# A change to a kernel

A Trainium2 kernel in raw Bass. Each change is traced through the code before it is run; then its result is given, and at the end why.

## The inputs

From the reference program:

~~~python
D_MODEL = 1024
BATCH = 1
SEQ = 512
DEPTH = 1
DEC_BATCH = 1
DEC_SEQ = 64
PAST_LEN = 512
CHUNK = 64
Q_BLOCK = 128
RMS_EPS = 1e-6
SUBLN_EPS = 1e-5
ROPE_THETA = 10000.0
DA_HEADS = 8
DA_DK = 64
DA_DV = 2 * DA_DK
DA_QK_WIDTH = DA_HEADS * 2 * DA_DK
DA_V_WIDTH = DA_HEADS * DA_DV
RG_WIDTH = D_MODEL
RG_BLOCKS = 16
RG_BW = RG_WIDTH // RG_BLOCKS
RG_C = 8.0
CONV_W = 4
N_BRANCH = 2
IN_COLS = 2 * DA_QK_WIDTH + DA_V_WIDTH + 2 * RG_WIDTH + N_BRANCH * D_MODEL
SPLIT_AT = (DA_QK_WIDTH, 2 * DA_QK_WIDTH, 2 * DA_QK_WIDTH + DA_V_WIDTH,
            2 * DA_QK_WIDTH + DA_V_WIDTH + RG_WIDTH, 2 * DA_QK_WIDTH + DA_V_WIDTH + 2 * RG_WIDTH)
MEM_LEN = 256
CA_HEADS = 4
CA_DH = D_MODEL // CA_HEADS
PK_HEADS = 8
PK_DQ = 256
PK_DHALF = PK_DQ // 2
PK_NKEYS = 128
PK_EXPERTS = PK_NKEYS * PK_NKEYS
PK_TOPK = 16
PEER_BLOCK = 256
kernel_name = "hybrid_diffattn_rglru_peer_stream_step"
~~~

The reference program's inputs, by name, type and shape:

~~~text
x_prompt: float32 [1, 512, 1024]
x_sample: float32 [1, 64, 1024]
cache_attn_k: float32 [1, 1, 512, 16, 64]
cache_attn_v: float32 [1, 1, 512, 8, 128]
cache_mem_k: float32 [1, 1, 256, 4, 256]
cache_mem_v: float32 [1, 1, 256, 4, 256]
state_conv: float32 [1, 1, 3, 1024]
state_rglru: float32 [1, 1, 1024]
mem_prompt: float32 [1, 256, 1024]
g_mix: float32 [1, 1024]
w_in: float32 [1, 1024, 7168]
lam_q1: float32 [1, 64]
lam_k1: float32 [1, 64]
lam_q2: float32 [1, 64]
lam_k2: float32 [1, 64]
g_subln: float32 [1, 128]
conv_w: float32 [1, 4, 1024]
conv_b: float32 [1, 1024]
rg_wa: float32 [1, 16, 64, 64]
rg_ba: float32 [1, 1024]
rg_wx: float32 [1, 16, 64, 64]
rg_bx: float32 [1, 1024]
rg_lambda: float32 [1, 1024]
w_out: float32 [1, 1024, 1024]
g_cross: float32 [1, 1024]
g_mem: float32 [1, 1024]
w_cq: float32 [1, 1024, 1024]
w_ck: float32 [1, 1024, 1024]
w_cv: float32 [1, 1024, 1024]
w_co: float32 [1, 1024, 1024]
g_ffn: float32 [1, 1024]
w_pq: float32 [1, 1024, 2048]
pk_keys1: float32 [1, 8, 128, 128]
pk_keys2: float32 [1, 8, 128, 128]
peer_u: float32 [1, 16384, 1024]
peer_v: float32 [1, 16384, 1024]
g_final: float32 [1024]
~~~

## The kernel

This version passes the check below. Parts that the changes do not touch are left out, as marked.

~~~python
import math
import concourse.bass as bass
import numpy as np
from concourse import mybir
F32 = mybir.dt.float32
F32R = mybir.dt.float32r
U32 = mybir.dt.uint32
ALU = mybir.AluOpType
ACT = mybir.ActivationFunctionType
AX = mybir.AxisListType.X
P = 128
D = 1024
KT = D // P
# ... lines 14 to 25 left out
PK_HEADS, NKEYS, TOPK = 8, 128, 16
# ... lines 27 to 29 left out
BANK = 512
BANKS = 8
# ... lines 32 to 41 left out
GROUPS = NKEYS // EG
TB = 32
DENSE = 3
TD = DENSE * P
TBN = TD // TB
SLOTS = PK_HEADS * TOPK
STEPS4 = SLOTS // 2
STEPS = STEPS4 + SLOTS
# ... lines 50 to 69 stand in the diff
    def __init__(self, eng, sem):
        self.eng, self.sem, self.n, self.i, self.per = eng, sem, 0, None, 0
    def done(self, ins):
        self.n += 1
        ins.then_inc(self.sem, 1)
        self.eng.wait_ge(self.sem, self.n if self.i is None else self.i * self.per + self.n)
# ... lines 76 to 80 left out
class Turns:
    def __init__(self):
        self.n, self.i, self.per = 0, None, 0
    def take(self):
        bank, value = self.n % BANKS, self.n // BANKS + 1
        self.n += 1
        return bank, value if self.i is None else self.i * (self.per // BANKS) + value
# ... lines 88 to 92 left out
def projection_turns(turns):
    first = [turns.take() for _ in range(TILES)]
# ... lines 95 to 99 left out
    while len(turning) < TILES:
# ... lines 101 to 116 left out
def encoder_layer(nc: bass.Bass, block, a: dict, o: dict):
    base = (nc.sbuf_base + 31) // 32 * 32
    cursor = [base]
    def put(name, shape, dt=F32, at=None):
        size = int(np.prod(shape[1:])) * 4
        where = cursor[0] if at is None else at
        t = nc.alloc_sbuf_tensor_at(name, shape, dt, offset=where)
# ... lines 124 to 134 left out
    ident = put("ident", [P, P])
    gain_at = cursor[0]
    gain = put("gain", [P, D])
# ... lines 138 to 140 left out
    class Region:
        def __init__(self, start=arena):
            self.at = start
        def put(self, name, shape, dt=F32):
            size = (int(np.prod(shape[1:])) * 4 + 31) // 32 * 32
            t = nc.alloc_sbuf_tensor_at(name, shape, dt, offset=self.at)
# ... lines 147 to 149 left out
    at = 0
# ... lines 151 to 179 left out
    vtok = r.put("vtok", [P, TILES, D])
# ... lines 181 to 196 left out
    osb = r.put("osb", [P, D])
# ... lines 198 to 203 left out
    probs = [nc.alloc_sbuf_tensor_at("probs0", [P, 2, NT], F32, offset=prob_at), r.put("probs1", [P, 2, NT])]
    assert r.at <= vtok_at + (TILES - 1) * D * 4
# ... lines 206 to 208 left out
    mvt = r.put("mvt", [P, 2, MT, D])
    cp = r.put("cp", [P, 2, D])
    cpT = r.put("cpT", [P, D])
# ... lines 212 to 223 left out
    full_work = rank_work(r, "f", PK_HEADS)
    assert r.at <= wL_at
    r = Region()
    hot1 = r.put("hot1", [P, 2, 8, NKEYS])
    hot2 = r.put("hot2", [P, 2, 8, NKEYS])
# ... lines 229 to 232 left out
    after_xn = after_xres + 2 * D * 4
    r = Region(after_xn)
    pqT = r.put("pqT", [P, 2, 4, NT])
    keys = r.put("keys", [P, 2 * PK_HEADS, NKEYS])
    ssb4_at = r.at
    r = Region(after_xn)
    ring = r.put("ring", [P, RING, 2 * D])
    dots = r.put("dots", [P, STEPS])
    acted = r.put("acted", [P, STEPS])
    coef = r.put("coef", [P, STEPS])
    gates_of = r.put("gates_of", [P, STEPS])
    place_of = r.put("place_of", [P, STEPS], U32)
    assert r.at >= ssb4_at + 8192
    yg_at = r.at
    yg = r.put("yg", [P, 2, D])
    ge = r.put("ge", [P, GE_RING, TD])
    iota = r.put("iota", [P, NKEYS])
    fold = r.put("fold", [P, NS_TOK])
    chosen_at = r.at
# ... lines 252 to 258 stand in the diff
    uH = nc.alloc_sbuf_tensor_at("uH", [P, U_RING, KT, P], F32R, offset=wH_at)
    uL = nc.alloc_sbuf_tensor_at("uL", [P, U_RING, KT, P], F32R, offset=wL_at)
    vraw = nc.alloc_sbuf_tensor_at("vraw", [P, V_RING, D], F32, offset=wH_at + half_slots)
    ssb = [nc.alloc_sbuf_tensor_at(f"ssb{i}", [P, 2 * PK_HEADS, NKEYS], F32, offset=at)
           for i, at in enumerate([yg_at, *ssb_at, wL_at + half_slots, ssb4_at])]
    cst = [nc.alloc_sbuf_tensor_at(f"cst{s}", [P, NKEYS, TB], F32, offset=at + half_slots)
# ... lines 265 to 267 left out
    gf = r.put("gf", [P, GF_RING, TD])
    assert r.at <= raw_at
    x2b = [nc.alloc_sbuf_tensor_at(f"x2b{i}", [P, D], F32, offset=at) for i, at in
# ... lines 271 to 276 stand in the diff
    r_d = nc.dram_tensor("r_scratch", (KT, P, NT), F32).ap()
    x2_d = nc.dram_tensor("x2_scratch", (NT, D), F32).ap()
    ge_d = nc.dram_tensor("ge_scratch", (NKEYS, P, TD), F32).ap()
    ss_d = nc.dram_tensor("ss_scratch", (P, 2 * PK_HEADS, NKEYS), F32).ap()
    c_d = nc.dram_tensor("c_scratch", (TBN, P, NKEYS, TB), F32).ap()
    S = nc.alloc_semaphore
    raw_in = [S(f"raw_in{j}") for j in range(2)]
    high_done = S("high_done")
    w_ready = S("w_ready")
    w_free = S("w_free")
    filled = [S(f"filled{b}") for b in range(BANKS)]
    emptied = [S(f"emptied{b}") for b in range(BANKS)]
    ve_step = S("ve_step")
    names = """const_in gain_in gain_used memx_in x_in ssq_clear ssq_ready var_ready std_ready xn_ready acth_done
        out_done lamp_in sp_neg sp_exp sp_one sp_ln lam_sums lam_exp lam_ready conv_done gate_ready m_ready
        root_ready yrec_ready rot_ready rope_in sc_ready nm_ready p_ready a_ready t_ready aT_ready pv_done
        osb_ready ovar_ready ostd_ready on_ready yt_ready merged mh_done ml_done sat_in turned_used mask_in mem_in
        cs_ready cm_ready ce_ready cn_ready ct_ready cpT_ready co_ready ch_done cl_done res_ready x2_store
# ... lines 295 to 301 stand in the diff
     osb_ready, ovar_ready, ostd_ready, on_ready, yt_ready, merged, mh_done, ml_done, sat_in, turned_used, mask_in, mem_in,
     cs_ready, cm_ready, ce_ready, cn_ready, ct_ready, cpT_ready, co_ready, ch_done, cl_done, res_ready, x2_store,
# ... lines 304 to 310 stand in the diff
    sa_store = [S(f"sa_store{j}") for j in range(2)]
    r_store = [S(f"r_store{j}") for j in range(2)]
    k_store = [S(f"k_store{j}") for j in range(2)]
    c_store = [S(f"c_store{j}") for j in range(2)]
    c_in = [S(f"c_in{j}") for j in range(CG_RING)]
    ge_store = [S(f"ge_store{j}") for j in range(GE_RING)]
    ge_in = [S(f"ge_in{j}") for j in range(GE_RING)]
    u_in = [S(f"u_in{j}") for j in range(U_RING)]
    v_in = [S(f"v_in{j}") for j in range(V_RING)]
    gather_in = [S(f"gather_in{j}") for j in range(RING)]
    ss_store = [S(f"ss_store{j}") for j in range(2)]
    y_store = [S(f"y_store{j}") for j in range(2)]
# ... lines 323 to 328 left out
    def halves(b):
        return ps[:, b * BANK:(b + 2) * BANK].rearrange("p (c n) -> p c n", n=BANK)[:, :, 0:HALF]
    @block.sync
    def _(sp):
# ... lines 333 to 338 left out
        for n in range(NKEYS):
# ... lines 340 to 354 left out
        for q in range(V_RING):
            sp.wait_ge(ge_store[q], 16 * NKEYS // GE_RING)
# ... lines 357 to 360 left out
        for q in range(NKEYS - V_RING):
# ... lines 362 to 367 left out
    def _(pool):
        with pool.Fori(0, PRE_CHUNKS // 2) as i:
            for s in range(4):
# ... lines 371 to 375 left out
                pool.sem_inc(taken_up, 1)
# ... lines 377 to 388 left out
        def gather(s):
            if s >= RING:
                pool.wait_ge(acc_done, s - RING + 1)
            if s == STEPS4:
                pool.wait_ge(tile3_ready, 1)
            pool.indirect_dma_start(out=ring[:, s % RING, :], out_offset=None, in_=a["uv"],
                                    in_offset=bass.IndirectOffsetOnAxis(ap=place_of[:, s:s + 1], axis=0))\
                .then_inc(gather_in[s % RING], 16)
        def two_halves(out, of):
            for half in range(2):
                pool.dma_start(out[half * NS_TOK:(half + 1) * NS_TOK, 0:STEPS4],
                               of[0:NS_TOK, half * STEPS4:(half + 1) * STEPS4]).then_inc(picks_in, 16)
        issued = 0
        for n in range(NKEYS):
            low(n)
            if n == PICKS_AT:
                pool.wait_ge(picks_ready, 1)
                two_halves(place_of, eu)
            if n == PICKS_AT + 1:
                pool.wait_ge(ssb_ready, N_PQ * TILES)
                pool.wait_ge(picks_in, 32)
                for s in range(RING):
                    gather(s)
                issued = RING
# ... lines 413 to 419 stand in the diff
            gather(s)
    @block.tensor
    def _(pe):
# ... lines 423 to 443 left out
        def chunk(slot, groups, after=None):
# ... lines 445 to 459 left out
        def feature_chunk(slot, n_tok, n_parts, after=None):
            def make(blk, part):
# ... lines 462 to 466 left out
                return (lambda b: bank(b, n_tok)), terms
            chunk(slot, [make(blk, part) for blk in range(4) for part in range(n_parts)], after)
        def token_group(slot, i, rows, t0):
# ... lines 470 to 473 left out
            return (lambda b: bank(b, CHUNK, rows)), terms
# ... lines 475 to 477 left out
        def turn_tile(i, first, rows):
            pe.wait_ge(xn_ready, first + i + 1)
            for half in range(2):
                b, value = turns.take()
                pe.wait_ge(emptied[b], value)
                for k in range(4):
                    src = xn[0:rows[i], (first + i) % 2, (half * 4 + k) * P:(half * 4 + k + 1) * P]
                    mm = pe.transpose(ps[:, b * BANK + k * rows[i]:b * BANK + (k + 1) * rows[i]], src,
                                      ident[0:rows[i], 0:rows[i]])
# ... lines 487 to 663 left out
        def cross_scores(i):
# ... lines 665 to 667 left out
            for h in range(CA_HEADS):
                out = ps[0:rows, 2 * (i % 2) * BANK + h * MEM:2 * (i % 2) * BANK + (h + 1) * MEM]
                mm = fill(out, [(qcT[:, 2 * h + k, T0[i]:T0[i] + rows], mkT[:, src, 2 * h + k, :]) for k in range(2)])
            mm.then_inc(cs_ready, 1)
        def cross_rest(i):
# ... lines 673 to 676 left out
            for m in range(2 * CA_HEADS):
                b = 4 + m // 4
                mm = pe.transpose(ps[:, b * BANK + (m % 4) * rows:b * BANK + (m % 4 + 1) * rows],
                                  cp[0:rows, i % 2, m * P:(m + 1) * P], ident[0:rows, 0:rows])
# ... lines 681 to 686 left out
            for blk in range(KT):
                h = blk // 2
                out = ps[:, (6 + blk // 4) * BANK + (blk % 4) * rows:(6 + blk // 4) * BANK + (blk % 4 + 1) * rows]
# ... lines 690 to 700 left out
        def scores_of(c):
# ... lines 702 to 705 left out
            for i in SCORED:
                b, value = turns.take()
                pe.wait_ge(emptied[b], value)
                for s in range(4):
                    mm = pe.matmul(ps[0:ROWS[i], b * BANK + s * P:b * BANK + (s + 1) * P],
# ... lines 711 to 719 left out
        def up(n, between):
# ... lines 721 to 724 left out
            for k in range(KT):
                h, l = uH[:, n % U_RING, k, :], uL[:, n % U_RING, k, :]
                for w, (lhs, rhs) in enumerate(((h, actH[:, k, 0:TD]), (h, actL[:, k, 0:TD]), (l, actH[:, k, 0:TD]))):
                    mm = pe.matmul(bank(b, TD), lhs, rhs, start=k == 0 and w == 0, stop=k == KT - 1 and w == 2)
                if k == KT // 2 - 1:
                    between(2 * n)
            mm.then_inc(u_done, 1)
            between(2 * n + 1)
        def turn_choices():
# ... lines 734 to 749 stand in the diff
        def gates_behind(h):
            if h == 2 * TURN_AT + 1:
                turn_choices()
            if h == 2 * HOT_AT - 1:
                pe.wait_ge(chT_copied, DENSE)
            for g in range(HOTS):
                if hot_place(g) == h:
                    c_tokens(g)
        for n in range(NKEYS):
            up(n, gates_behind)
        def down(q):
# ... lines 761 to 766 stand in the diff
                                   start=q == 0, stop=q == NKEYS - 1)
            mm.then_inc(d_done, 1)
        pe.wait_ge(c_copied, 2 * HOTS)
        for q in range(NKEYS):
            down(q)
        pe.wait_ge(acc_done, STEPS)
        pe.wait_ge(fold_ready, 1)
        pe.wait_ge(ge_ready, NKEYS)
        for half in range(2):
            mm = pe.matmul(bank(6 + half, CHUNK, NS_TOK), fold[:, :], yg[:, 0, half * CHUNK:(half + 1) * CHUNK],
# ... lines 777 to 779 left out
    def _(act):
# ... lines 781 to 785 left out
        def skip(n):
            for _ in range(n):
# ... lines 788 to 792 left out
        act.dma_start(ident[:, :], a["ident"]).then_inc(const_in, 16)
# ... lines 794 to 813 left out
        def high_tile(i, pair):
                for half, (b, value) in enumerate(pair):
                    act.wait_ge(filled[b], value)
                    act.activation(actH[:, half * 4:half * 4 + 4, T0[i]:T0[i] + ROWS[i]],
                                   bank(b, 4 * ROWS[i]).rearrange("p (k t) -> p k t", k=4), ACT.Copy)\
# ... lines 819 to 828 left out
        for q in range(N_CK * 4):
            b, value = wait_filled()
            act.activation(mk_sb[:, q, :], bank(b, MEM), ACT.Copy).then_inc(emptied[b], 1)
            act.wait_ge(emptied[b], value + 1)
        act.dma_start(o["mkT"].rearrange("(k p) m -> p k m", p=P), mk_sb[:, :, :]).then_inc(out_done, 16)
        for c in range(N_CV):
            for i in range(MT):
                b, value = wait_filled()
                act.activation(mv_sb[:, i, c * CHUNK:(c + 1) * CHUNK], bank(b), ACT.Copy).then_inc(emptied[b], 1)
# ... lines 838 to 846 left out
        def projections(j, s, first=False, j_old=None, stored=None):
            if not first:
                act.wait_ge(conv_done, j_old + 1)
            for part in range(2):
                b, _ = wait_filled()
                if part == 0:
                    act.activation(rxp[:, s, 3:3 + HALF], bank(b, HALF), ACT.Copy).then_inc(emptied[b], 1)
                else:
                    act.activation(rxp[:, s, 3 + HALF:3 + NP_TOK], bank(b, NP_TOK - HALF), ACT.Copy)
                    act.activation(rxp[:, s, SEG + 3:XPW], ps[:, b * BANK + NP_TOK - HALF:b * BANK + HALF],
                                   ACT.Copy).then_inc(emptied[b], 1)
# ... lines 858 to 860 left out
            for dst, func in ((gel, ACT.Gelu), (sgr, ACT.Sigmoid), (sga, ACT.Sigmoid)):
                if dst is sga and not first:
                    act.wait_ge(sa_store[s], stored)
                for part in range(2):
                    b, value = wait_filled()
                    act.activation(dst[:, s, part * HALF:(part + 1) * HALF], bank(b, HALF), func).then_inc(emptied[b], 1)
# ... lines 867 to 905 left out
        def turned(u):
# ... lines 907 to 914 left out
            b, _ = wait_filled()
# ... lines 916 to 919 left out
        for u, (kind, c, i) in enumerate(TUNITS):
            b, value = turns.take()
            if kind == "v":
                act.wait_ge(filled[b], value)
                act.activation(vtok[0:ROWS[i], i, c * CHUNK:(c + 1) * CHUNK], bank(b, CHUNK, ROWS[i]),
                               ACT.Copy).then_inc(emptied[b], 1)
# ... lines 926 to 969 left out
        def copy_turned(u):
# ... lines 971 to 976 left out
            if i < TILES - 1:
                n = P * (i + 1)
                act.activation(aT[:, u % 2, 0:n], bank(b, n), ACT.Copy).then_inc(aT_ready, 1)
            else:
                n = (PAST // P) * rows
                act.activation(aT[:, u % 2, 0:n], bank(b, n), ACT.Copy)
                act.activation(aT[0:rows, u % 2, n:n + rows], ps[0:rows, b * BANK + n:b * BANK + n + rows],
                               ACT.Copy).then_inc(aT_ready, 1)
        def copy_outputs(i):
            rows = ROWS[i]
            act.wait_ge(pv_done, HEADS * (i + 1))
            act.activation(osb[0:rows, :], ps[0:rows, 6 * BANK:8 * BANK], ACT.Copy).then_inc(osb_ready, 1)
# ... lines 989 to 992 left out
        def merged_high(i):
            act.wait_ge(merged, i + 1)
            act.activation(actH[:, :, T0[i]:T0[i] + ROWS[i]], sat[:, :, 0:ROWS[i]], ACT.Copy).then_inc(mh_done, 1)
# ... lines 996 to 1028 left out
        def norm_behind(variances):
            _, second, turning = projection_turns(turns)
# ... lines 1031 to 1052 left out
        for q in range(N_CQ * 4):
            for part in range(2):
                b, _ = wait_filled()
                act.activation(qcT[:, q, part * HALF:(part + 1) * HALF], bank(b, HALF), ACT.Copy,
                               scale=CA_DH ** -0.5).then_inc(emptied[b], 1)
        def cross_exps(i):
# ... lines 1059 to 1062 left out
            for h in range(CA_HEADS):
                c = 4 * (i % 2) + h
                at = 2 * (i % 2) * BANK + h * MEM
                ins = act.activation(cp[0:rows, i % 2, h * MEM:(h + 1) * MEM], ps[0:rows, at:at + MEM],
# ... lines 1067 to 1069 left out
        for i in range(TILES):
# ... lines 1071 to 1074 left out
            for m in range(2):
                ins = act.activation(cpT[:, m * 4 * rows:(m + 1) * 4 * rows], bank(4 + m, 4 * rows), ACT.Copy)
# ... lines 1077 to 1080 left out
            for m in range(2):
                act.activation(actH[:, 4 * m:4 * m + 4, T0[i]:T0[i] + rows],
                               bank(6 + m, 4 * rows).rearrange("p (k t) -> p k t", k=4), ACT.Copy).then_inc(ch_done, 1)
# ... lines 1084 to 1089 left out
        act.dma_start(iota[:, :], a["iota"]).then_inc(iota_in, 16)
# ... lines 1091 to 1093 left out
        def copy_scores(c):
            for i in SCORED:
                b, _ = wait_filled()
                four = slice(4 * c, 4 * c + 4)
                if i == DENSE:
# ... lines 1099 to 1103 left out
                act.activation(dst, bank(b, CHUNK, ROWS[i]).rearrange("p (s n) -> p s n", s=4), ACT.Copy)\
                   .then_inc(emptied[b], 1)
                act.wait_ge(emptied[b], _ + 1)
                act.sem_inc(ssb_ready, 1)
                if i == DENSE:
                    act.dma_start(ss_d[:, four, :], stage[:, c % 2]).then_inc(ss_store[c % 2], 16)
        for c in range(N_PQ):
            for q in range(4):
                for part in range(2):
                    b, _ = wait_filled()
                    act.activation(pqT[:, c % 2, q, part * HALF:(part + 1) * HALF], bank(b, HALF), ACT.Copy)\
# ... lines 1115 to 1117 left out
        def high(n):
# ... lines 1119 to 1121 left out
            else:
                act.wait_ge(w_free, 4 + 2 * (PRE_CHUNKS - 1))
            act.activation(uH[:, n % U_RING].rearrange("p k n -> p (k n)"), uraw[:, n % U_RING, :], ACT.Copy)\
               .then_inc(hi_done, 1)
# ... lines 1126 to 1131 stand in the diff
        act.dma_start(ssb[DENSE][:, :, :], ss_d).then_inc(ss_in, 16)
        def gelu(n):
            act.wait_ge(u_done, n + 1)
            if n >= GE_RING:
                act.wait_ge(ge_store[n % GE_RING], 16 * (n // GE_RING))
            act.activation(ge[:, n % GE_RING, :], bank(6 + n % 2, TD), ACT.Gelu).then_inc(ge_ready, 1)
            act.wait_ge(ge_ready, n + 1)
            act.dma_start(ge_d[n], ge[:, n % GE_RING, :]).then_inc(ge_store[n % GE_RING], 16)
        def exps(n, g):
            act.wait_ge(gexp_in, n)
            act.activation(g, g, ACT.Exp).then_inc(gexp_out, 1)
        def copy_choices():
# ... lines 1144 to 1150 stand in the diff
            s = tb % 2
            if g % 4 == 0 and tb >= 2:
                act.wait_ge(c_store[s], 16 * (tb // 2))
            for half in range(2):
# ... lines 1155 to 1161 stand in the diff
        def coefficient(s):
            act.wait_ge(dot_ready, s + 1)
            act.activation(acted[:, s:s + 1], dots[:, s:s + 1], ACT.Gelu).then_inc(acted_ready, 1)
            act.wait_ge(acted_ready, s + 1)
            if s == 0:
                act.wait_ge(picks_in, 64)
            if s == STEPS4:
                act.wait_ge(gates_ready, 3)
            act.activation(coef[:, s:s + 1], acted[:, s:s + 1], ACT.Copy, scale=gates_of[:, s:s + 1])\
               .then_inc(coef_ready, 1)
        for n in range(NKEYS):
            if n + 3 < NKEYS:
                high(n + 3)
# ... lines 1175 to 1184 stand in the diff
                exps(1, chosen[0:NS_TOK, DENSE, 2, :])
            if n == EXPD_AT:
                exps(1 + DENSE, chosen[:, 0:DENSE, 2, :])
            if n == TURN_AT:
# ... lines 1189 to 1197 stand in the diff
                act.wait_ge(u_done, NKEYS)
                for i in range(TILES):
                    act.dma_start(x2b[i][0:ROWS[i], :], x2_d[T0[i]:T0[i] + ROWS[i], :]).then_inc(x2_in, 16)
                act.dma_start(gain[:, :], a["gains"][4]).then_inc(gain_in, 16)
        for j, i in enumerate(LAST):
# ... lines 1203 to 1210 left out
            act.wait_ge(y_ready, j + 1)
# ... lines 1212 to 1215 left out
    def _(ve):
        turns = Turns()
        step = Steps(ve, ve_step)
# ... lines 1219 to 1222 left out
        def skip(n):
            for _ in range(n):
# ... lines 1225 to 1227 left out
        def normalise(n_tiles, src, n):
# ... lines 1229 to 1234 left out
            ve.tensor_scalar(rstd, sm["ssq"][:, 0:n_tiles], 1.0 / D, RMS_EPS, ALU.mult, ALU.add).then_inc(var_ready, 1)
# ... lines 1236 to 1254 left out
        def low_parts(tile, i, take):
            for half, (b, value) in enumerate(take):
                ve.wait_ge(acth_done, 2 * tile + half + 1)
                cut = (slice(None), slice(half * 4, half * 4 + 4), slice(T0[i], T0[i] + ROWS[i]))
                ve.tensor_tensor(actL[cut], bank(b, 4 * ROWS[i]).rearrange("p (k t) -> p k t", k=4),
# ... lines 1260 to 1268 left out
        ve.tensor_scalar(one, exp_, 1.0, None, ALU.add).then_inc(sp_one, 1)
# ... lines 1270 to 1272 left out
        step.done(ve.tensor_reduce(lamt[:, 0:1], lamp[:, 0:DK], AX, ALU.add))
        ve.tensor_reduce(lamt[:, 1:2], lamp[:, 2 * DK:3 * DK], AX, ALU.add).then_inc(lam_sums, 1)
        ve.wait_ge(sp_ln, 1)
        step.done(ve.tensor_scalar(mag, one, -1.0, None, ALU.add))
# ... lines 1277 to 1351 left out
        for u, (kind, c, i) in enumerate(TUNITS):
# ... lines 1353 to 1358 left out
            if kind != "v":
# ... lines 1360 to 1380 left out
                ve.tensor_tensor(rot[0:rows, r, :], rot1[0:rows, :], rot2[0:rows, :], ALU.add).then_inc(rot_ready, 1)
# ... lines 1382 to 1397 left out
        def combine(u):
# ... lines 1399 to 1411 left out
            ve.scalar_tensor_tensor(p1, p1, rz[:, 0:1], p2, ALU.mult, ALU.add).then_inc(a_ready, 1)
# ... lines 1413 to 1421 left out
        def merge(i):
# ... lines 1423 to 1436 left out
            ve.tensor_tensor(sat[:, :, 0:rows], sat[:, :, 0:rows], rt[:, :, 0:rows], ALU.add).then_inc(merged, 1)
# ... lines 1438 to 1456 left out
        def project_and_norm(n, variances):
# ... lines 1458 to 1461 left out
            for c, groups in enumerate((first, second)):
                for i, (b, value) in enumerate(groups):
# ... lines 1464 to 1466 left out
                    ve.tensor_tensor(part, part, bank(b, CHUNK, rows), ALU.add).then_inc(emptied[b], 1)
# ... lines 1468 to 1472 left out
                    ve.tensor_scalar(rstd, sm["ssq"][0:rows, i:i + 1], 1.0 / D, RMS_EPS, ALU.mult, ALU.add)\
# ... lines 1474 to 1487 left out
        def cross_maxima(i):
# ... lines 1489 to 1491 left out
            rows, at = ROWS[i], 2 * (i % 2) * BANK
            ve.tensor_reduce(sm["nmax"][0:rows, 4 * (i % 2):4 * (i % 2) + 4],
                             ps[0:rows, at:at + 2 * BANK].rearrange("p (h n) -> p h n", h=CA_HEADS), AX, ALU.max,
                             negate=True).then_inc(cm_ready, 1)
        def cross_low(i):
            rows = ROWS[i]
            for m in range(2):
                ve.wait_ge(ch_done, 2 * i + m + 1)
                cut = (slice(None), slice(4 * m, 4 * m + 4), slice(T0[i], T0[i] + rows))
                ve.tensor_tensor(actL[cut], bank(6 + m, 4 * rows).rearrange("p (k t) -> p k t", k=4),
                                 actH[cut].bitcast(F32), ALU.subtract).then_inc(cl_done, 1)
        cross_maxima(0)
        for i in range(TILES):
# ... lines 1505 to 1511 left out
            ve.tensor_tensor(heads, heads, rz.unsqueeze(2).broadcast_to([rows, CA_HEADS, MEM]), ALU.mult)\
# ... lines 1513 to 1520 left out
        def best_of(n, values, best_values, best_places, rows):
# ... lines 1522 to 1530 left out
            for s in range(n):
                ins = ve.max(best_values[0:rows, s, 8:16], values[0:rows, s, :])
            step.done(ins)
# ... lines 1534 to 1546 stand in the diff
        def accumulate(s):
# ... lines 1548 to 1561 stand in the diff
        def rank(i, first, n, work, between):
            rows, at = ROWS[i], min(i, DENSE)
            pick, top, topi, topf, best, besti, bestf = work
            mine = slice(first * TOPK, (first + n) * TOPK)
# ... lines 1566 to 1571 left out
            for grid, xs, ys in ((sums[0:rows, :, 0:WIDE * TOPK], slice(0, WIDE), slice(0, TOPK)),
                                 (sums[0:rows, :, WIDE * TOPK:GRID], slice(WIDE, TOPK), slice(0, NARROW))):
                shape = [rows, n, xs.stop - xs.start, ys.stop]
                ins = ve.tensor_tensor(grid.rearrange("p h (x y) -> p h x y", y=ys.stop),
                                       pairs[:, :, 0, xs].unsqueeze(3).broadcast_to(shape),
                                       pairs[:, :, 1, ys].unsqueeze(2).broadcast_to(shape), ALU.add)
# ... lines 1578 to 1586 left out
            ve.tensor_scalar(whole, p, 1.0 / TOPK, -0.5 * (TOPK - 1) / TOPK, ALU.mult, ALU.add)
            step.done(ve.tensor_scalar(other, p, 1.0 / NARROW, -0.5 * (NARROW - 1) / NARROW, ALU.mult, ALU.add))
            ve.tensor_scalar(whole, whole, ROUND, None, ALU.add)
            step.done(ve.tensor_scalar(other, other, ROUND, None, ALU.add))
            ve.tensor_scalar(whole, whole, -ROUND, None, ALU.add)
            step.done(ve.tensor_scalar(other, other, -ROUND, float(WIDE - WIDE * TOPK // NARROW), ALU.add, ALU.add))
            step.done(ve.tensor_tensor(whole, whole, other, ALU.max))
            ve.scalar_tensor_tensor(place, whole, -float(TOPK), p, ALU.mult, ALU.add)
            step.done(ve.scalar_tensor_tensor(other, whole, -float(NARROW), p, ALU.mult, ALU.add))
            step.done(ve.scalar_tensor_tensor(place, other, -float(WIDE * TOPK - WIDE * NARROW), place, ALU.add, ALU.max))
            if i == DENSE:
                ve.wait_ge(picks_in, 64)
            g = chosen[0:rows, at, 2, mine].rearrange("p (h t) -> p h t", t=TOPK)
            ins = ve.tensor_tensor(g, best[0:rows], best[0:rows, :, 0:1].broadcast_to([rows, n, TOPK]), ALU.subtract)
            if first + n == PK_HEADS:
# ... lines 1602 to 1607 left out
            for half in range(2):
                step.done(ve.tensor_tensor(flat, bestf[0:rows, half].rearrange("p h t -> p (h t)").unsqueeze(2)
                                           .broadcast_to(long), iota16[0:rows, :].unsqueeze(1).broadcast_to(long),
                                           ALU.is_equal))
                step.done(ve.tensor_tensor(hit, hit, indices[:, :, half].unsqueeze(2).broadcast_to(cube), ALU.mult))
                step.done(ve.tensor_reduce(chosen[0:rows, at, half, mine], flat, AX, ALU.add))
                between()
            between()
        def expert_places(i, out):
            rows = ROWS[i]
            first, second = (chosen[0:rows, DENSE, half, :] for half in range(2))
            step.done(ve.scalar_tensor_tensor(first, first, float(NKEYS), second, ALU.mult, ALU.add))
            step.done(ve.tensor_copy(out, first))
        def normalise_gates(i, rows, out):
            g = chosen[0:rows, i, 2, :].rearrange("p (h t) -> p h t", t=TOPK)
            total = sm["pk"][0:rows, 8:16]
            step.done(ve.tensor_reduce(total, g, AX, ALU.add))
            step.done(ve.reciprocal(total, total))
            step.done(ve.tensor_tensor(out.rearrange("p (h t) -> p h t", t=TOPK), g,
                                       total.unsqueeze(2).broadcast_to([rows, PK_HEADS, TOPK]), ALU.mult))
        ve.wait_ge(iota_in, 16)
        def rank_pair(i, c):
            ve.wait_ge(ssb_ready, c * TILES + SCORED.index(i) + 1)
            rank(i, 2 * c, 2, pair_work, nothing)
        for i, c in ((4, 0), (0, 0), (4, 1), (0, 1), (4, 2), (4, 3)):
            rank_pair(i, c)
        expert_places(4, eu[0:NS_TOK, :])
        ve.sem_inc(picks_ready, 1)
        for c in (2, 3):
            rank_pair(0, c)
# ... lines 1638 to 1665 stand in the diff
                normalise_gates(DENSE, P, gates_of[:, STEPS4:STEPS])
                ve.sem_inc(gates_ready, 2)
            if g >= 2:
# ... lines 1669 to 1680 stand in the diff
            g = q // EG
            ve.wait_ge(ge_in[q % GE_RING], 16 * (q // GE_RING + 1))
            if q % EG == 0:
                ve.wait_ge(c_in[g % CG_RING], 16 * (g // CG_RING + 1))
            if q >= GF_RING:
                ve.wait_ge(d_done, q - GF_RING + 1)
# ... lines 1687 to 1697 stand in the diff
        def add_residual(j):
            i = LAST[j]
            rows = ROWS[i]
            if i == 3:
                part = yg[:, 1, :]
            elif i == 4:
                ve.wait_ge(folded, 1)
                part = ps[0:rows, 6 * BANK:8 * BANK]
            else:
                ve.wait_ge(d_done, NKEYS)
                part = ps[:, 2 * i * BANK:(2 * i + 2) * BANK]
            ve.tensor_tensor(x2b[i][0:rows, :], x2b[i][0:rows, :], part, ALU.add).then_inc(res_ready, 1)
        add_residual(0)
        for j, i in enumerate(LAST):
# ... lines 1712 to 1716 left out
            ve.tensor_scalar(rstd, sm["ssq"][0:rows, i:i + 1], 1.0 / D, RMS_EPS, ALU.mult, ALU.add)\
# ... lines 1718 to 1720 left out
            ve.scalar_tensor_tensor(yout[0:rows, j % 2, :], x2b[i][0:rows, :], rstd, gain[0:rows, :],
                                    ALU.mult, ALU.mult).then_inc(y_ready, 1)
INPUTS = ["wts", "wu", "wv", "uv", "ident", "x", "mem", "gains", "par", "lamp", "gsub", "ropec", "ropes", "ropen", "mask", "ckT", "cv",
          "cmkT", "cmv", "keysT", "iota"]
OUTPUTS = {"y": (NT, D), "k": (NT, D), "v": (NT, D), "mkT": (D, MEM), "mv": (MEM, D), "cstate": (P, KT, 6),
           "hstate": (P, KT, 2)}
def layout(p):
    p = {name: np.asarray(value) for name, value in p.items()}
    f32 = np.float32
    def pieces(w):
        n = w.shape[1] // CHUNK
        return w.reshape(2, 4, P, n, CHUNK).transpose(3, 0, 2, 1, 4).reshape(2 * n, P, PIECE)
    w_in = p["w_in"][0]
    q, k, v, rx, rg, ga, gr = (w_in[:, c * D:(c + 1) * D] for c in range(7))
    recurrent = np.concatenate([w[:, j * P:(j + 1) * P] for j in range(N_RG) for w in (rx, rg, gr, ga)], axis=1)
    u, v_rows = p["peer_u"][0], p["peer_v"][0]
    wu = u.reshape(NKEYS, NKEYS, KT, P).transpose(1, 3, 2, 0).reshape(NKEYS, P, D)
    wv = v_rows.reshape(NKEYS, NKEYS, D).transpose(1, 0, 2)
# ... lines 1739 to 1741 left out
    def columns(x):
        return np.moveaxis(x.reshape(x.shape[:-1] + (KT, P)), (-2, -1), (0, 1))
    par = np.zeros((KT, P, PAR_N), f32)
    for at, w in ((0, p["rg_wa"][0]), (P, p["rg_wx"][0])):
# ... lines 1746 to 1748 left out
    for at, name in ((PAR_CB, "conv_b"), (PAR_BA, "rg_ba"), (PAR_BX, "rg_bx")):
# ... lines 1750 to 1753 left out
    lamp = np.concatenate([np.broadcast_to(lams, (P, 4 * DK)), p["rg_lambda"][0].reshape(KT, P).T], axis=1)
# ... lines 1755 to 1763 left out
    keys = np.stack([p["pk_keys1"][0], p["pk_keys2"][0]], axis=1).reshape(2 * PK_HEADS, NKEYS, P)
    arrays = {
        "wts": wts, "wu": wu, "wv": wv, "uv": np.concatenate([u, v_rows], axis=1), "ident": np.eye(P, dtype=f32),
        "x": np.concatenate([p["x_prompt"][0], p["x_sample"][0]]), "mem": p["mem_prompt"][0],
        "gains": np.broadcast_to(gains[:, None, :], (5, P, D)), "par": par, "lamp": lamp,
        "gsub": p["g_subln"][0][:, None], **rope, "mask": mask,
        "ckT": p["cache_attn_k"][0, 0].reshape(PAST, HEADS, P).transpose(1, 2, 0),
        "cv": p["cache_attn_v"][0, 0].reshape(PAST // P, P, D).transpose(1, 0, 2),
        "cmkT": p["cache_mem_k"][0, 0].reshape(MEM, D).T, "cmv": p["cache_mem_v"][0, 0].reshape(MEM, D),
        "keysT": keys.transpose(2, 0, 1), "iota": np.broadcast_to(np.arange(P, dtype=f32), (P, P)),
# ... lines 1774 to 1795 left out
~~~

## The check

Each version is built for the chip and then run in the instruction-level simulator with its race detector on. The run must end, and the outputs must be finite and agree with the reference within bounds. A version can fail by a data race, a semaphore race, a deadlock, NaN or inf, wrong values, a read of memory that it has not written, or a refusal by the build. The simulator fills memory that was never written with NaN and refuses most reads of bytes that still belong to an earlier tile. The race detector takes semaphore waits and drains, with what follows from them, as order. Queue order serves between TensorE's matmuls and transposes, except in the row-tile case below; on another engine it does not order a compute instruction's write after an earlier compute instruction's read, whatever the distance. It also counts as data races, when nothing orders them, two engines on one PSUM bank and 32-partition quadrant, reads included; two matmuls from different row tiles of one tiling mode into one bank and quadrant; and two Pool instructions in which different Q7 cores both read or both write the same 16 partitions, the cores being counted from each operand's start partition. A wait on an engine's compute instruction covers its earlier compute instructions. Most reads of SBUF or PSUM bytes last written under another tensor's name are refused, padding included.

## Change 1, to the kernel above

~~~diff
--- before.py
+++ after.py
@@ -50,20 +50,15 @@
 RING = 4
 U_RING = V_RING = GE_RING = GF_RING = CG_RING = 4
 HOTS = TD // 8
-PICKS_AT, GATES_AT, EXP4_AT, EXPD_AT, TURN_AT, EXP3_AT, HOT_AT, HOT_TO = 5, 13, 5, 54, 60, 78, 75, 127
-RANK_STEPS = 8
-RANKED = 3 * RANK_STEPS
-EARLY_STEPS = 64
+PICKS_AT, GATES_AT, EXP4_AT, EXPD_AT, TURN_AT, EXP3_AT, HOT_AT, HOT_TO = 5, 16, 5, 42, 48, 56, 54, 127
+EARLY_STEPS = STEPS4
+LAG = 2
 WIDE, NARROW = 4, 4
 GRID = WIDE * TOPK + (TOPK - WIDE) * NARROW
 def hot_place(g):
     return 2 * HOT_AT + g * 2 * (HOT_TO - HOT_AT) // HOTS
 def hot_of_step(s):
-    return (s - RANKED) * HOTS // (EARLY_STEPS - RANKED)
-def step_place(s):
-    if s < RANKED:
-        return 12 + int(2.5 * (s + 1))
-    return hot_place(hot_of_step(s)) // 2 if s < EARLY_STEPS else 2 * NKEYS
+    return s * HOTS // EARLY_STEPS
 NEG = -3.0e38
 ROUND = 1.5 * 2.0 ** 23
 class Steps:
@@ -252,7 +247,7 @@
     chosen = r.put("chosen", [P, DENSE + 1, 3, SLOTS])
     eu = r.put("eu", [P, SLOTS], U32)
     assert r.at <= nc.sbuf_usable_end, r.at
-    chosenT = nc.alloc_sbuf_tensor_at("chosenT", [P, 3, TD], F32, offset=chosen_at)
+    chosenT = nc.alloc_sbuf_tensor_at("chosenT", [P, 2, TD], F32, offset=chosen_at)
     iota16 = iota[:, 0:TOPK]
     stage = nc.alloc_sbuf_tensor_at("stage", [P, 2, 4, NKEYS], F32, offset=gain_at)
     uraw = nc.alloc_sbuf_tensor_at("uraw", [P, U_RING, D], F32, offset=raw_at)
@@ -271,6 +266,10 @@
            enumerate([wH_at + i * D * 4 for i in range(4)] + [wL_at])]
     yout = nc.alloc_sbuf_tensor_at("yout", [P, 2, D], F32, offset=wL_at + D * 4)
     ps = nc.alloc_psum_tensor("ps", [P, BANKS * BANK], F32)
+    iota_ps = ps[:, 6 * BANK + TD:7 * BANK]
+    gates_ps = ps[:, 3 * BANK:3 * BANK + TD]
+    yg4 = ps[:, 4 * BANK:6 * BANK]
+    C_BANKS = 3
     def bank(b, n=BANK, rows=P):
         return ps[0:rows, b * BANK:b * BANK + n]
     sa_d = nc.dram_tensor("sa_scratch", (KT, P, NT), F32).ap()
@@ -295,7 +294,7 @@
         keys_in iota_in ssb_ready gexp_in gexp_out chosen_ready chT_ready chT_copied
         hot_ready c_filled c_copied u_done ge_ready gf_ready d_done hi_done lo_done rows_in picks_ready picks_in
         dot_ready acted_ready coef_ready acc_done gates_ready tile3_ready fold_ready folded
-        x2_in y_ready taken_up ss_in""".split()
+        x2_in y_ready taken_up ss_in iota_copied yg4_copied""".split()
     (const_in, gain_in, gain_used, memx_in, x_in, ssq_clear, ssq_ready, var_ready, std_ready, xn_ready, acth_done,
      out_done, lamp_in, sp_neg, sp_exp, sp_one, sp_ln, lam_sums, lam_exp, lam_ready, conv_done, gate_ready, m_ready,
      root_ready, yrec_ready, rot_ready, rope_in, sc_ready, nm_ready, p_ready, a_ready, t_ready, aT_ready, pv_done,
@@ -304,7 +303,7 @@
      keys_in, iota_in, ssb_ready, gexp_in, gexp_out, chosen_ready, chT_ready, chT_copied,
      hot_ready, c_filled, c_copied, u_done, ge_ready, gf_ready, d_done, hi_done, lo_done, rows_in, picks_ready, picks_in,
      dot_ready, acted_ready, coef_ready, acc_done, gates_ready, tile3_ready, fold_ready, folded,
-     x2_in, y_ready, taken_up, ss_in) = [S(name) for name in names]
+     x2_in, y_ready, taken_up, ss_in, iota_copied, yg4_copied) = [S(name) for name in names]
     ck_in = [S(f"ck_in{j}") for j in range(2)]
     cv_in = [S(f"cv_in{j}") for j in range(2)]
     par_in = [S(f"par_in{j}") for j in range(2)]
@@ -413,7 +412,7 @@
             if n == GATES_AT:
                 pool.wait_ge(gates_ready, 1)
                 two_halves(gates_of, chosen[:, DENSE, 2, :])
-            while issued >= RING and step_place(issued - RING) + 4 <= n:
+            while RING <= issued < EARLY_STEPS and hot_place(hot_of_step(issued - LAG)) // 2 + 4 <= n:
                 gather(issued)
                 issued += 1
         for s in range(issued, STEPS):
@@ -734,16 +733,17 @@
             pe.wait_ge(chosen_ready, 1)
             for i in range(DENSE):
                 for s in range(3):
-                    mm = pe.transpose(ps[:, i * BANK + s * P:i * BANK + (s + 1) * P], chosen[:, i, s, :], ident[:, :])
+                    at = i * BANK + s * P if s < 2 else 3 * BANK + i * P
+                    mm = pe.transpose(ps[:, at:at + P], chosen[:, i, s, :], ident[:, :])
                 mm.then_inc(chT_ready, 1)
         def c_tokens(g):
             pe.wait_ge(hot_ready, g + 1)
             for half in range(2):
                 q = 2 * g + half
-                if q >= 4:
-                    pe.wait_ge(c_copied, q - 3)
+                if q >= C_BANKS:
+                    pe.wait_ge(c_copied, q - C_BANKS + 1)
                 for t in range(4):
-                    at = (q % 4) * BANK + t * P
+                    at = (q % C_BANKS) * BANK + t * P
                     mm = pe.matmul(ps[:, at:at + P], hot1[:, g % 2, 4 * half + t, :], hot2[:, g % 2, 4 * half + t, :],
                                    start=True, stop=True)
                 mm.then_inc(c_filled, 1)
@@ -761,6 +761,8 @@
             pe.wait_ge(gf_ready, q + 1)
             pe.wait_ge(v_in[q % V_RING], 16 * (q // V_RING + 1))
             for i in range(DENSE):
+                if q == 0 and i == DENSE - 1:
+                    pe.wait_ge(yg4_copied, 1)
                 for half in range(2):
                     mm = pe.matmul(bank(2 * i + half), gf[:, q % GF_RING, i * P:(i + 1) * P],
                                    vraw[:, q % V_RING, half * CHUNK:(half + 1) * CHUNK],
@@ -1126,6 +1128,8 @@
         for n in range(2):
             high(n)
         copy_scores(N_PQ - 1)
+        act.wait_ge(iota_in, 16)
+        act.activation(iota_ps, iota[:, :], ACT.Copy).then_inc(iota_copied, 1)
         high(2)
         for j in range(2):
             act.wait_ge(ss_store[j], 16 * N_PQ // 2)
@@ -1144,7 +1148,7 @@
             act.wait_ge(chT_ready, DENSE)
             for i in range(DENSE):
                 act.activation(chosenT[:, :, i * P:(i + 1) * P],
-                               ps[:, i * BANK:i * BANK + 3 * P].rearrange("p (s t) -> p s t", s=3),
+                               ps[:, i * BANK:i * BANK + 2 * P].rearrange("p (s t) -> p s t", s=2),
                                ACT.Copy).then_inc(chT_copied, 1)
         def copy_gates(g):
             tb, at = g // 4, 8 * (g % 4)
@@ -1155,7 +1159,7 @@
                 q = 2 * g + half
                 act.wait_ge(c_filled, q + 1)
                 act.activation(cst[s][:, :, at + 4 * half:at + 4 * half + 4],
-                               bank(q % 4).rearrange("p (t e) -> p e t", t=4), ACT.Copy).then_inc(c_copied, 1)
+                               bank(q % C_BANKS).rearrange("p (t e) -> p e t", t=4), ACT.Copy).then_inc(c_copied, 1)
             if g % 4 == 3:
                 act.wait_ge(c_copied, 2 * g + 2)
                 act.dma_start(c_d[tb], cst[s][:, :, :]).then_inc(c_store[s], 16)
@@ -1175,10 +1179,10 @@
             for h in (2 * n, 2 * n + 1):
                 for g in range(HOTS):
                     if hot_place(g) == h:
+                        for s in range(EARLY_STEPS):
+                            if hot_of_step(s) == g - 1:
+                                coefficient(s)
                         copy_gates(g)
-                        for s in range(RANKED, EARLY_STEPS):
-                            if hot_of_step(s) == g:
-                                coefficient(s)
                 if h % 2 == 0:
                     gelu(n)
             if n == EXP4_AT:
@@ -1189,9 +1193,11 @@
                 copy_choices()
             if n == EXP3_AT:
                 exps(2 + DENSE, chosen[:, DENSE, 2, :])
-            for s in range(RANKED):
-                if step_place(s) + 1 == n:
-                    coefficient(s)
+        for s in range(EARLY_STEPS):
+            if hot_of_step(s) == HOTS - 1:
+                coefficient(s)
+        act.wait_ge(acc_done, EARLY_STEPS)
+        act.activation(yg[:, 0, :], yg4, ACT.Copy).then_inc(yg4_copied, 1)
         for s in range(EARLY_STEPS, STEPS):
             coefficient(s)
             if s == EARLY_STEPS:
@@ -1534,13 +1540,11 @@
             for s in range(n):
                 ins = ve.max_index(best_places[0:rows, s, 8:16], best_values[0:rows, s, 8:16], values[0:rows, s, :])
             step.done(ins)
-        def row_of(s):
-            return (0, 0) if s < STEPS4 else (1, 1)
         def dot(s):
             ve.wait_ge(gather_in[s % RING], 16 * (s // RING + 1))
             if s == 0:
                 ve.wait_ge(rows_in, 16)
-            x_at, _ = row_of(s)
+            x_at = 0 if s < STEPS4 else 1
             row = ring[:, s % RING, 0:D]
             ve.scalar_tensor_tensor(row, row, 1.0, xn[:, x_at, :], ALU.mult, ALU.mult, accum_out=dots[:, s:s + 1])\
               .then_inc(dot_ready, 1)
@@ -1548,14 +1552,16 @@
             ve.wait_ge(coef_ready, s + 1)
             if s:
                 ve.wait_ge(acc_done, s)
-            _, y_at = row_of(s)
-            ve.scalar_tensor_tensor(yg[:, y_at, :], ring[:, s % RING, D:2 * D], coef[:, s:s + 1], yg[:, y_at, :],
-                                    ALU.mult, ALU.add).then_inc(acc_done, 1)
+            y = yg4 if s < STEPS4 else yg[:, 1, :]
+            ve.scalar_tensor_tensor(y, ring[:, s % RING, D:2 * D], coef[:, s:s + 1], y, ALU.mult, ALU.add)\
+              .then_inc(acc_done, 1)
         steps = [0]
         def gathered():
-            dot(steps[0])
-            if steps[0]:
-                accumulate(steps[0] - 1)
+            s = steps[0]
+            if s < STEPS:
+                dot(s)
+            if s >= LAG:
+                accumulate(s - LAG)
             steps[0] += 1
         def nothing():
             pass
@@ -1638,28 +1644,29 @@
         ve.wait_ge(gexp_out, 1)
         normalise_gates(DENSE, NS_TOK, chosen[0:NS_TOK, DENSE, 2, :])
         ve.sem_inc(gates_ready, 1)
-        step.done(ve.memset(yg[:, :, :], 0.0))
+        ve.memset(yg4, 0.0)
+        step.done(ve.memset(yg[:, 1, :], 0.0))
         step.done(ve.tensor_tensor(fold[:, :], ident[:, 0:NS_TOK], ident[:, NS_TOK:P], ALU.add))
         ve.sem_inc(fold_ready, 1)
         ve.wait_ge(ssb_ready, N_PQ * TILES)
         for i in range(1, DENSE):
-            rank(i, 0, PK_HEADS, full_work, gathered)
+            rank(i, 0, PK_HEADS, full_work, nothing)
         def dense_gates():
             ve.wait_ge(gexp_out, 2)
             for i in range(DENSE):
                 normalise_gates(i, P, chosen[:, i, 2, :])
             ve.sem_inc(chosen_ready, 1)
         turn = [0]
-        def gathered_and_gates():
+        def gates_at_first():
             if turn[0] == 0:
                 dense_gates()
             turn[0] += 1
-            gathered()
         ve.wait_ge(ss_in, 16)
-        rank(DENSE, 0, PK_HEADS, full_work, gathered_and_gates)
+        rank(DENSE, 0, PK_HEADS, full_work, gates_at_first)
         expert_places(3, place_of[:, STEPS4:STEPS])
         ve.sem_inc(tile3_ready, 1)
         ve.wait_ge(chT_copied, DENSE)
+        ve.wait_ge(iota_copied, 1)
         for g in range(HOTS):
             if g == HOTS // 4:
                 ve.wait_ge(gexp_out, 3)
@@ -1669,12 +1676,12 @@
                 ve.wait_ge(c_filled, 2 * (g - 1))
             shape = [P, 8, NKEYS]
             now = slice(8 * g, 8 * g + 8)
-            ve.tensor_tensor(hot1[:, g % 2], iota[:, :].unsqueeze(1).broadcast_to(shape),
+            ve.tensor_tensor(hot1[:, g % 2], iota_ps.unsqueeze(1).broadcast_to(shape),
                              chosenT[:, 0, now].unsqueeze(2).broadcast_to(shape), ALU.is_equal)
-            step.done(ve.tensor_tensor(hot2[:, g % 2], iota[:, :].unsqueeze(1).broadcast_to(shape),
+            step.done(ve.tensor_tensor(hot2[:, g % 2], iota_ps.unsqueeze(1).broadcast_to(shape),
                                        chosenT[:, 1, now].unsqueeze(2).broadcast_to(shape), ALU.is_equal))
             ve.tensor_tensor(hot2[:, g % 2], hot2[:, g % 2],
-                             chosenT[:, 2, now].unsqueeze(2).broadcast_to(shape), ALU.mult).then_inc(hot_ready, 1)
+                             gates_ps[:, now].unsqueeze(2).broadcast_to(shape), ALU.mult).then_inc(hot_ready, 1)
             while steps[0] < EARLY_STEPS and hot_of_step(steps[0]) <= g:
                 gathered()
         def weigh(q):
@@ -1687,11 +1694,19 @@
             ve.tensor_tensor(gf[:, q % GF_RING, :].rearrange("p (b t) -> p b t", t=TB),
                              ge[:, q % GE_RING, :].rearrange("p (b t) -> p b t", t=TB), cgs[g % CG_RING][:, :, q % EG, :],
                              ALU.mult).then_inc(gf_ready, 1)
+        while steps[0] < EARLY_STEPS + LAG:
+            accumulate(steps[0] - LAG)
+            steps[0] += 1
+        steps[0] = EARLY_STEPS
         for q in range(NKEYS):
             weigh(q)
             if steps[0] < STEPS:
-                gathered()
-        accumulate(STEPS - 1)
+                dot(steps[0])
+            if steps[0] >= EARLY_STEPS + LAG:
+                accumulate(steps[0] - LAG)
+            steps[0] += 1
+        for s in range(steps[0] - LAG, STEPS):
+            accumulate(s)
         ve.wait_ge(gain_in, 16 * 5)
         ve.wait_ge(x2_in, 16 * TILES)
         ve.wait_ge(acc_done, STEPS)
~~~

### Trace

1. The hunks, in order.
 - Constants: PICKS_AT to HOT_TO retimed, `EARLY_STEPS = STEPS4` (64), `LAG = 2`; `step_place`, `RANKED` gone.
 - `chosenT` shrinks to two planes.
 - PSUM views: `iota_ps` (bank 6, columns 384 to 511), `gates_ps` (bank 3, columns 0 to 383), `yg4` (banks 4 and 5), `C_BANKS = 3`.
 - Semaphores `iota_copied`, `yg4_copied`.
 - Pool: gather pacing.
 - TensorE: gate transposes go to bank 3, `c_tokens` cycles banks 0 to 2, `down(0)` waits for `yg4_copied`.
 - ScalarE: copies iota to PSUM, copies two planes in `copy_choices`, moves coefficients, copies `yg4` to `yg[:, 0, :]`.
 - VectorE: accumulation into `yg4` with lag 2, memset of `yg4`, ranks with no gather steps, hot vectors read `iota_ps` and `gates_ps`, drain loops.

2. Sizes of the views. `iota_ps` runs from 6*512+384 to 7*512, which is 128 columns; `iota` is [P, 128]. `gates_ps` is 384 columns inside bank 3. `yg4` is 1024 columns, two banks, and VectorE and ScalarE may span banks. `chosenT` of 2*384 = 768 floats lies in the part of `chosen` for tiles 0 and 1; tile 3 starts at float 1152. Shapes close.

3. Operand legality. `ve.tensor_tensor(hot1, iota_ps..., chosenT...)` has one PSUM input. The gate multiply has `hot2` in SBUF and `gates_ps` in PSUM. `scalar_tensor_tensor(y, ring, coef, y)` with y = `yg4` has one PSUM tensor input and a float32 output. The Trainium skill allows VectorE one PSUM tensor input, so all three are legal. No Pool instruction touches PSUM.

4. The `yg4` memset. It comes before `ve.wait_ge(ssb_ready, N_PQ * TILES)`. Could score traffic be in banks 4 or 5? Before it stands `ve.wait_ge(gexp_out, 1)`. That increment is `exps(1, ...)` at n = 5 on ScalarE, which follows `copy_scores(N_PQ - 1)`, and a wait on it covers earlier compute instructions of that engine. Each score copy waited for its fill. The memset is ordered after them.

5. Gates. `turn_choices` writes bank 3 for i = 0, 1, 2 and then increments `chT_ready`. `copy_choices` waits for 3, and VectorE waits `chT_copied` DENSE, so its reads of `gates_ps` follow. `c_tokens` uses q % 3, so it never enters bank 3. `down` writes bank 3, but only after `c_copied` reaches 96, which needs `hot_ready` 48, incremented by the last gate multiply. Closed.

6. Bank recycling in `c_tokens`. At q = 3 the wait is `c_copied` 1, at q = 95 it is 93, and the copy reads `bank(q % C_BANKS)`. Consistent.

7. Lag and deadlock. `hot_of_step(s) = s*48//64` gives 0, 0, 1, 2, 3, 3 for s = 0 to 5. At s = 2 (g = 1) VectorE does `dot(2)` and `accumulate(0)`, needing `coef_ready` 1. ScalarE issues coefficients 0 and 1 before `copy_gates(1)`, needing `dot_ready` 2 from g = 0. At s = 5 (g = 3), `accumulate(3)` needs coefficient 3, with `hot_of_step(3)` = 2, issued before `copy_gates(3)`. ScalarE's own prior needs are `copy_gates(2)`, filled after `hot_ready` 3, already given. The gather of s waits `acc_done` s-3, which is `accumulate(s-4)`, issued at step s-2. No cycle appears. At the end `accumulate(62)` and `accumulate(63)` run in the drain loop, and ScalarE issues the last coefficient (s = 63, `hot_of_step` 47) after its n loop. The late phase does dots 64 up, accumulates 64 when `steps[0]` is 66, and finishes with the final loop.

8. `yg4` to SBUF. ScalarE waits `acc_done` 64, copies, and increments `yg4_copied`; TensorE waits for that before i = 2, whose banks are 4 and 5. Between the memset and that copy, `up` uses 6 and 7 and `c_tokens` 0 to 2. The fold matmul of `yg[:, 0]` comes later on TensorE than the wait. Closed.

9. `iota_ps`, the write. ScalarE's order is `high(0)`, `high(1)`, `copy_scores(N_PQ - 1)`, `act.activation(iota_ps, iota, ACT.Copy)`, `high(2)`. Bank 6 is also the bank of `up(0)`, since `gelu` reads `bank(6 + n % 2, TD)`. Does anything hold `up(0)` until the copy is done? `iota_copied` is awaited only in `ve.wait_ge(iota_copied, 1)`; the diff adds no TensorE wait for it. The wait lines of `up` are left out, but the signals ScalarE gives for chunk 0 (`hi_done` 1) and for the emptied score banks all come before the iota copy. Only `hi_done` 3, for `up(2)`, comes after it. So `up(0)` may write bank 6 columns 0 to 383 while ScalarE writes columns 384 to 511 in the same quadrants. Disjoint columns do not help: the Trainium skill's PSUM page says that a different address in the same bank and quadrant still collides.

10. `iota_ps`, the reads. Both `is_equal` instructions of each hot group read bank 6 on VectorE, for g = 0 to 47. Meanwhile TensorE runs `up(n)`. With HOT_AT = 54, `hot_place(g)` is 108 + g*146//48: 108, 111, 114, and so on. Between `c_tokens(0)` and `c_tokens(1)` TensorE writes the second half of chunk 54 and both halves of chunk 55, and chunk 54 is in bank 6. Is VectorE kept off bank 6 in that time? The printed wait for group g is `c_filled` 2*(g-1), two groups back, and TensorE's wait is `hot_ready` g+1 only at `c_tokens`. So after `c_tokens(0)`, `hot1` of g = 2 may be read from bank 6 while `up(55)` or `up(56)` streams, and 56 is even. For g = 0, VectorE's start depends on `chT_copied` and `iota_copied`, with TensorE meanwhile going on from the turn at 48 through even chunks 50 and 52. Nothing orders these reads against writes to bank 6.

11. ScalarE's side of the same bank. `gelu(n)` for even n reads bank 6 in columns 0 to 383 and waits only `u_done`; VectorE's hot reads carry no relation to it. Reads against reads of two engines count as well. The data itself survives: `start` clears written bits over the bank, not the bytes, and `up` writes only 384 columns. So the values would remain right if the accesses happened apart, and the failure is the bank conflict.

12. Weighing. The shared bank 6 fails in three pairings: ScalarE copy against `up(0)`, VectorE hot reads against even `up`, and VectorE hot reads against even `gelu`. The first is met earliest; the second holds over 48 groups. The remaining changes closed on waits. The forecast is a data race by PSUM bank conflict, reported before any output comparison.

Verdict before the run: it fails with a data race (chance of passing: 4 in 100).

### Result

The version failed with a data race.

~~~text
PsumBankConflict: PSUM bank conflict (core 0): Activation WRITE(ps) and the earlier PE WRITE(ps) both use PSUM bank 6, partitions 0-31, and nothing orders them: the earlier instruction is PE instruction #5123 and engine Activation is only synchronized with PE instructions through #5104.
Prior Instruction I-6911 :  PE Matmult out=[dt.float32@ps_set+3072:[[4096, 128], [1, 384]]] in=[dt.float32r@actH_50_set+3456:[[4608, 128], [1, 384]], dt.float32r@uH_140_set+768:[[4096, 128], [1, 128]]] start_tensor_calc=False stop_tensor_calc=False tile_size=(128, 128) tile_position=(0, 0) 
Current Instruction I-12938 : ACT Activation wait:S[iota_in]>=16 out=[dt.float32@ps_set+3456:[[4096, 128], [1, 128]]] in=[dt.float32@iota_133_set:[[128, 128], [1, 128]], 0, 1, 0] func=ActivationFunctionType.Copy  update:S[iota_copied]++1
~~~

## Trying a fix

Step 9 found it. ScalarE's write at `ps` offset 3456 is `iota_ps`, bank 6; PE's at 3072 is `up(0)`, k = 6, `uH` slot 0. Counting matmuls back from #5123 puts its first at #5105, one past #5104. Steps 10 and 11 name the same bank's readers, so the view itself must leave bank 6.

~~~diff
--- before.py
+++ after.py
@@ -267,5 +267,5 @@
     yout = nc.alloc_sbuf_tensor_at("yout", [P, 2, D], F32, offset=wL_at + D * 4)
     ps = nc.alloc_psum_tensor("ps", [P, BANKS * BANK], F32)
-    iota_ps = ps[:, 6 * BANK + TD:7 * BANK]
+    iota_ps = ps[:, 3 * BANK + TD:4 * BANK]
     gates_ps = ps[:, 3 * BANK:3 * BANK + TD]
     yg4 = ps[:, 4 * BANK:6 * BANK]
~~~

Bank 3 has 128 columns free behind `gates_ps`. The last score fills precede the copy; `turn_choices` follows it through `gexp_out` 2 and `chosen_ready`; `down` follows the last hot reads through `c_copied` 96. `up` and `gelu` keep bank 6 alone. The transposes clear written bits in bank 3 but leave the iota bytes. The remaining risk is a second fault in the coefficient order or the `yg4` sums, hidden so far; the printed waits close there. Chance of passing: 85 in 100.

The patched version passed the check.

The run confirms that bank 3 orders every access to `iota_ps` that the check looks at, and that nothing hidden behind the first fault fails; on a chip the patched version was not run. The patch cures the fault with one line. It adds no wait and gives up no part of the change. No other printed place needs mending.

## Why change 1 failed

The rule is that of the PSUM page of the Trainium skill: two engines may not be in one bank and 32-partition quadrant together, whatever the columns. Before the change the hot vectors read `iota` from SBUF, so in the stretch of `up` ScalarE met bank 6 only in `gelu`, behind `u_done`.

On a chip the collision, if the two overlap, raises `PSUM_COLLISION`, and the ScalarE write is mostly dropped, so iota could be wrong.

The trace in hindsight. Step 9 decided it. Its order rested partly on the left-out wait lines of `up`; the message confirms the gap.

Two steps say too much. Step 10 says of the hot reads "Nothing orders these reads against writes to bank 6"; `ve.wait_ge(c_filled, 2 * (g - 1))` does order earlier writes, as the step itself quotes. In the other direction `pe.wait_ge(hot_ready, g + 1)` holds the `up` writes after `c_tokens(g)` behind the reads of group g. For g of 2 or more, what is left unordered lies among the `up` writes between `c_tokens(g - 2)` and `c_tokens(g)`. It is not always all of them: before group 2, `accumulate(0)` waits for coefficient 0, which ScalarE issues after `gelu(55)`, so `up(55)`, which the step names, is over by then and `up(56)` is what can meet the reads. Step 11 says that `gelu(n)` waits only for `u_done` and that the hot reads carry no relation to it: `gelu` also waits for `ge_store` from n = 4 on, and `copy_gates(g)` waits for `c_filled`, which follows `hot_ready`, so a `gelu` after `copy_gates(g)` is ordered after the reads of group g.

The further pairs of steps 10 and 11 were not reported by a run; the patched version has neither, since `iota_ps` left bank 6.

To carry over. When a spare corner of a PSUM bank is given to a second engine, list every other engine's access to that bank in the same quadrants and find the semaphore, or the chain of semaphores, between them; disjoint columns are no protection.
